# A change to a kernel

A Trainium2 kernel in raw Bass. Each change is traced through the code before it is run; then its result is given, and at the end why.

## The inputs

From the reference program:

~~~python
D_MODEL = 1024
BATCH = 1
SEQ = 1024
DEPTH = 1
MIX_WIDTH = D_MODEL
DA_HEADS = 4
DA_QK_DIM = 64
DA_V_DIM = 2 * DA_QK_DIM
DA_WIDTH = DA_HEADS * DA_V_DIM
Q_BLOCK = 128
ML_HEADS = 4
ML_QK_DIM = 64
ML_V_DIM = 128
ML_WIDTH = ML_HEADS * ML_V_DIM
ML_CONV = 4
ML_CHUNK = 64
FORGET_BIAS_LO = 3.0
FORGET_BIAS_HI = 6.0
REL_BUCKETS = 32
REL_MAX_DIST = 128
N_EXPERTS = 32
TOP_K = 4
D_FF = D_MODEL
SWIGLU_LIMIT = 7.0
SWIGLU_ALPHA = 1.702
MOE_BLOCK = 128
NORM_EPS = 1e-5
DA_Q_COLS = DA_HEADS * 2 * DA_QK_DIM
DA_K_COLS = DA_HEADS * 2 * DA_QK_DIM
DA_V_COLS = DA_WIDTH
ML_Q_COLS = ML_HEADS * ML_QK_DIM
ML_K_COLS = ML_HEADS * ML_QK_DIM
ML_V_COLS = ML_WIDTH
ML_O_COLS = ML_WIDTH
ML_GATE_COLS = 2 * ML_HEADS
IN_COLS = DA_Q_COLS + DA_K_COLS + DA_V_COLS + ML_Q_COLS + ML_K_COLS + ML_V_COLS + ML_O_COLS + ML_GATE_COLS
kernel_name = "hymba_diffattn_mlstm_moe_block"
_drawn_inputs = setup_inputs
def setup_inputs(seed: int = 0) -> dict:
    key = jax.random.key(seed)
    ks = jax.random.split(key, 24)
    def nrm(k, shape, s):
        return s * jax.random.normal(k, shape, jnp.float32)
    forget_b = jnp.linspace(FORGET_BIAS_LO, FORGET_BIAS_HI, ML_HEADS, dtype=jnp.float32)[None] + nrm(ks[10], (DEPTH, ML_HEADS), 0.1)
    input_b = nrm(ks[11], (DEPTH, ML_HEADS), 0.1)
    return {
        "x": jax.random.normal(ks[0], (BATCH, SEQ, D_MODEL), jnp.float32),
        "norm_attn_g": 1.0 + nrm(ks[1], (DEPTH, D_MODEL), 0.02),
        "w_in": nrm(ks[2], (DEPTH, D_MODEL, IN_COLS), D_MODEL ** -0.5),
        "rel_bias_table": nrm(ks[3], (REL_BUCKETS, DA_HEADS), 0.5),
        "lambda_q1": nrm(ks[4], (DEPTH, DA_QK_DIM), 0.1),
        "lambda_k1": nrm(ks[5], (DEPTH, DA_QK_DIM), 0.1),
        "lambda_q2": nrm(ks[6], (DEPTH, DA_QK_DIM), 0.1),
        "lambda_k2": nrm(ks[7], (DEPTH, DA_QK_DIM), 0.1),
        "diff_norm_g": 1.0 + nrm(ks[8], (DEPTH, DA_WIDTH), 0.02),
        "mlstm_conv_w": nrm(ks[9], (DEPTH, ML_CONV, ML_Q_COLS + ML_K_COLS), 0.5),
        "mlstm_conv_b": nrm(ks[12], (DEPTH, ML_Q_COLS + ML_K_COLS), 0.02),
        "mlstm_gate_b": jnp.concatenate([input_b, forget_b], axis=-1),
        "mlstm_o_b": nrm(ks[13], (DEPTH, ML_WIDTH), 0.1),
        "mlstm_norm_g": 1.0 + nrm(ks[14], (DEPTH, ML_WIDTH), 0.02),
        "w_out": nrm(ks[15], (DEPTH, MIX_WIDTH, D_MODEL), MIX_WIDTH ** -0.5),
        "norm_ffn_g": 1.0 + nrm(ks[16], (DEPTH, D_MODEL), 0.02),
        "router_w": nrm(ks[17], (DEPTH, D_MODEL, N_EXPERTS), D_MODEL ** -0.5),
        "router_b": nrm(ks[18], (DEPTH, N_EXPERTS), 0.01),
        "expert_w_gu": nrm(ks[19], (DEPTH, N_EXPERTS, D_MODEL, 2 * D_FF), D_MODEL ** -0.5),
        "expert_b_gu": nrm(ks[20], (DEPTH, N_EXPERTS, 2 * D_FF), 0.01),
        "expert_w_down": nrm(ks[21], (DEPTH, N_EXPERTS, D_FF, D_MODEL), D_FF ** -0.5),
        "expert_b_down": nrm(ks[22], (DEPTH, N_EXPERTS, D_MODEL), 0.01),
        "final_norm_g": 1.0 + nrm(ks[23], (D_MODEL,), 0.02),
    }
def setup_inputs(seed=0):
    import zlib
    import numpy as np
    out = dict(_drawn_inputs(seed))
    spreads = {}
    factors = {'expert_b_gu': 8.0, 'expert_b_down': 8.0, 'final_norm_g': 2.91}
    for name, (base, spread) in spreads.items():
        noise = np.random.default_rng([zlib.crc32(name.encode()), seed]).standard_normal(out[name].shape)
        drawn = base * np.exp(spread * noise) if base else spread * noise
        out[name] = __import__('jax').numpy.asarray(drawn.astype(out[name].dtype))
    for name, factor in factors.items():
        out[name] = (out[name] * factor).astype(out[name].dtype)
    return out
~~~

## The kernel

This version passes the check below. Parts that the changes do not touch are left out, as marked.

~~~python
import math
from contextlib import ExitStack
import numpy as np
import concourse.bass as bass
from concourse import mybir
F32 = mybir.dt.float32
I32 = mybir.dt.int32
U32 = mybir.dt.uint32
ALU = mybir.AluOpType
ACT = mybir.ActivationFunctionType
AX = mybir.AxisListType.X
P = 128
SEQ = 1024
D = 1024
NT = SEQ // P
KD = D // P
HALF = 512
DAH, DQ, DV = 4, 64, 128
# ... lines 19 to 24 left out
N_EXP, TOP_K, D_FF = 32, 4, 1024
NF = D_FF // P
LIMIT, ALPHA = 7.0, 1.702
ITEM = 256
LISTS = SEQ // P
# ... lines 30 to 43 left out
class Steps:
    def __init__(self, eng, sem):
        self.eng, self.sem, self.n, self.base = eng, sem, 0, 0
    def do(self, ins):
        self.n += 1
        ins.then_inc(self.sem, 1)
        self.eng.wait_ge(self.sem, self.base + self.n)
def build(nc, x, norm_attn_g, w_in, rel_bias_table, lambda_q1, lambda_k1, lambda_q2, lambda_k2,
# ... lines 52 to 63 left out
    list_dram = nc.dram_tensor("list_dram", [P * N_EXP * LISTS, 1], I32).ap()
    with ExitStack() as ctx:
        def sb(name, shape, dt=F32):
            return ctx.enter_context(nc.sbuf_tensor(name, shape, dt))
        def sem(name):
            return ctx.enter_context(nc.semaphore(name))
        PS = ctx.enter_context(nc.psum_tensor("PS", [P, 8, HALF], F32))
        def bank(b):
            return PS[:, b, :]
        def banks2(b):
            return PS[:, b:b + 2, :].rearrange("p b n -> p (b n)")
        unit = [sb(f"unit{i}", [P, 4128 if i == 0 else 4096]) for i in range(6)]
        pairA, pairB = sb("pairA", [P, 8192]), sb("pairB", [P, 8192])
        unit10, unit11 = sb("unit10", [P, 4096]), sb("unit11", [P, 4096])
        scratch = sb("scratch", [P, 1024])
        def kn(t, k=KD):
            return t.rearrange("p (k n) -> p k n", k=k)
        group_w = [kn(unit[i][:, 0:4096]) for i in (2, 3, 0, 1, 4, 5)]
        x_raw = kn(pairB[:, :])
        hT = kn(pairA[:, :])
# ... lines 84 to 115 left out
        mixT = kn(pairA[:, :])
        w_o = [kn(unit[5][:, :], 4), kn(unit[2][:, :], 4)]
        x1 = kn(pairB[:, :])
# ... lines 119 to 121 left out
        b_gu_rows = unit11[0:N_EXP, 2048:4096]
        chosen = scratch[:, :].rearrange("p (t c e) -> p t c e", t=NT, c=TOP_K)
        b_down = pairA[0:N_EXP, 6144:7168]
        g_allT = kn(pairA[0:N_EXP, 7168:8192])
# ... lines 126 to 131 left out
        xg = kn(pairA[:, 0:2048], 2)
        xT = kn(pairA[:, 2048:4096])
        actT = kn(pairA[:, 4096:6144])
        y_rows = kn(pairA[:, 6144:8192], 2)
# ... lines 136 to 142 left out
        y_in = [unit[i][:, 0:4096].rearrange("p (c d) -> p c d", c=TOP_K) for i in range(4)]
        gain_wide = unit11[:, 0:1024]
        out_sb = kn(unit11[:, 1024:4096], 3)
        ident, ones, before = sb("ident", [P, P]), sb("ones", [P, P]), sb("before", [P, P])
        vec = sb("vec", [P, V_ROWS])
        gd_scaled = sb("gd_scaled", [P, DAH])
        gate_bias = sb("gate_bias", [64, 1])
        neg_half = sb("neg_half", [P, NT])
        ssq, rstd = sb("ssq", [P, NT]), sb("rstd", [P, NT])
        table = sb("table", [REL_BUCKETS, DAH])
        lam = sb("lam", [P, 4])
        a_col, em_col = sb("a_col", [P, NT, MLH]), sb("em_col", [P, NT, MLH])
        small = sb("small", [P, 32])
        rw = sb("rw", [P, KD, N_EXP])
        rb_wide = sb("rb_wide", [P, N_EXP])
        lanes = sb("lanes", [P, N_EXP])
        lg, top8 = sb("lg", [P, N_EXP]), sb("top8", [P, 8])
        idx8 = sb("idx8", [P, 8], U32)
        idxf = sb("idxf", [P, NT, TOP_K])
        gate = sb("gate", [P, NT, TOP_K])
# ... lines 163 to 169 stand in the diff
        cur_x, cur_y = sb("cur_x", [P, 2], I32), sb("cur_y", [P, 2], I32)
        b_gu = sb("b_gu", [P, N_EXP, 2 * NF])
        cur_b = sb("cur_b", [P, 2 * NF])
        counts = sb("counts", [P, N_EXP])
        item_e, item_col, item_n = (sb(n, [1, ITEMS + 1], I32) for n in ("item_e", "item_col", "item_n"))
        n_items = sb("n_items", [1, 1], I32)
        x_in = [sem(f"x_in{t}") for t in range(NT)]
        group_in = [sem(f"group_in{g}") for g in range(6)]
        (small_in, consts, vec_ps, vec_ready, strip_ps, strip_row_ready, strip_out, strip_in, mean_sq,
         rstd_ready, x_scaled, x_turned, hT_ready, proj_done, proj_evac, conv_done, sig_done, qk_done,
         log_f_in, log_f_part, em_in, em_ready, rows_ready, cols_ps, cols_ready, wide_ps, wide_ready,
         dve_step, act_step, pool_step) = (sem(n) for n in (
# ... lines 182 to 186 left out
        (ml_s_done, ml_e_ready, ml_d_ready, ml_w_ready, ml_h_done, ml_h_read, ml_norm_ready, ml_turned,
         ml_mixed, da_logits, da_max, da_exp, da_a_ready, da_aT_ps, da_aT_ready, da_o_done, da_o_read,
         da_norm_ready, da_turned, da_mixed, w_out_in0, w_out_in1) = (sem(n) for n in (
             "ml_s_done", "ml_e_ready", "ml_d_ready", "ml_w_ready", "ml_h_done", "ml_h_read",
             "ml_norm_ready", "ml_turned", "ml_mixed", "da_logits", "da_max", "da_exp", "da_a_ready",
             "da_aT_ps", "da_aT_ready", "da_o_done", "da_o_read", "da_norm_ready", "da_turned", "da_mixed",
             "w_out_in0", "w_out_in1"))
# ... lines 194 to 206 stand in the diff
         sig_ready, act_ready, yT_ps, yT_evac, y_ps, y_evac, y_out, gain_in, y_sum, out_ready) = (
            sem(n) for n in (
                "cur_x_ready", "cur_y_ready", "cur_b_ready", "xg_in", "xT_ps", "xT_evac", "gu_done",
                "glu_read", "lin_read", "sig_ready", "act_ready", "yT_ps", "yT_evac", "y_ps", "y_evac", "y_out",
                "gain_in", "y_sum", "out_ready"))
        lam_ready, lam_exp, item_iotas, tail_step, b_gu_in, v_ones = (sem(n) for n in (
            "lam_ready", "lam_exp", "item_iotas", "tail_step", "b_gu_in", "v_ones"))
        gate_bias_clear, pool_waited, y_sent, strip_flipped, strip_ready = (sem(n) for n in (
            "gate_bias_clear", "pool_waited", "y_sent", "strip_flipped", "strip_ready"))
        y_back = [sem(f"y_back{i}") for i in range(4)]
        out_sent = [sem(f"out_sent{i}") for i in range(3)]
        def wide(ap, n):
            return ap.unsqueeze(len(ap.shape)).broadcast_to(list(ap.shape) + [n])
        def again(ap, n):
            return ap.unsqueeze(1).broadcast_to([ap.shape[0], n, ap.shape[1]])
# ... lines 222 to 232 left out
        da_units = [(t, h) for t in range(NT) for h in range(DAH)]
        da_groups = []
        for t, h in da_units:
            da_groups.append([list(range(j, min(j + 4, t + 1))) for j in range(0, t + 1, 4)])
# ... lines 237 to 239 left out
        def _(sp):
# ... lines 241 to 250 left out
            shifted = bass.AP(strip_dram.tensor, 0, [[1, P], [STRIP + 1, DAH], [1, SEQ]])
# ... lines 252 to 270 left out
            sp.dma_start(b_gu_rows, expert_b_gu.rearrange("l e f -> (l e) f")).then_inc(b_gu_in, 16)
# ... lines 272 to 276 left out
            sp.wait_ge(out_proj_done, NT)
# ... lines 278 to 280 left out
            sp.dma_start(b_down, expert_b_down.rearrange("l e d -> (l e) d")).then_inc(b_down_in, 16)
            sp.wait_ge(list_out, 16 * NT * TOP_K)
            sp.dma_start(y_idx[:, :], list_dram.rearrange("(p c) o -> p (c o)", p=P)).then_inc(list_in, 16)
# ... lines 284 to 292 left out
            sp.wait_ge(items_ready, 1)
            last = sp.value_load(n_items[0:1, 0:1], min_val=N_EXP, max_val=ITEMS)
            with sp.Fori(N_EXP, ITEMS) as i:
                with sp.If(i < last):
                    item_weights(i, sp.value_load(item_e[0:1, bass.ds(i, 1)], min_val=0, max_val=N_EXP - 1))
            sp.wait_ge(y_sent, last + 1)
            sp.dma_start(gain_wide, final_norm_g.partition_broadcast(P)).then_inc(gain_in, 16)
            for t in range(NT):
                if t >= 4:
                    sp.wait_ge(y_sum, t - 3)
                sp.dma_start(y_in[t % 4], y_dram[P * TOP_K * t:P * TOP_K * (t + 1), :]
                             .rearrange("(p c) d -> p c d", c=TOP_K)).then_inc(y_back[t % 4], 16)
# ... lines 305 to 313 left out
        def _(pool):
# ... lines 315 to 318 left out
            pool.memset(ones[:, :], 1.0).then_inc(consts, 1)
            step.do(pool.memset(ident[:, :], 0.0))
            pool.affine_select(out=ident[:, :], in_=ident[:, :], compare_op=ALU.not_equal, fill=1.0, base=0,
# ... lines 322 to 329 left out
            step.do(pool.memset(before[:, :], 1.0))
            pool.affine_select(out=before[:, :], in_=before[:, :], compare_op=ALU.is_gt, fill=0.0, base=0,
# ... lines 332 to 336 left out
            pool.iota(lanes[:, :], pattern=[[1, N_EXP]], base=0, channel_multiplier=0,
                      allow_small_or_imprecise_dtypes=True).then_inc(row_ids, 1)
            pool.iota(row_id[:, :, :], pattern=[[P * TOP_K, NT], [1, TOP_K]], base=0,
                      channel_multiplier=TOP_K).then_inc(row_ids, 1)
            step.do(pool.memset(y_idx[:, :], NO_ROW))
            pool.dma_start(list_dram.rearrange("(p c) o -> p (c o)", p=P), y_idx[:, :]).then_inc(list_clear, 16)
            pool.wait_ge(qk_done, 4)
            step.do(pool.memset(above, 0.0))
            pool.affine_select(out=above, in_=above, compare_op=ALU.is_ge, fill=1e4, base=0,
                               pattern=[[1, P]], channel_multiplier=-1).then_inc(consts, 1)
            for n in range(NT):
                pool.wait_ge(mean_sq, NT + n + 1)
                pool.tensor_tensor(small[:, 4:8], small[:, 0:4], neg_half[:, 0:4], ALU.pow).then_inc(rstd_ready, 1)
# ... lines 350 to 359 stand in the diff
            pool.wait_ge(b_gu_turned, 1)
            pool.iota(val_e, pattern=[[0, ROUNDS], [1, N_EXP]], base=0, channel_multiplier=0,
                      allow_small_or_imprecise_dtypes=True).then_inc(item_iotas, 1)
            pool.iota(val_c, pattern=[[2, ROUNDS], [LISTS, N_EXP]], base=2, channel_multiplier=0,
# ... lines 364 to 376 stand in the diff
                    pool.indirect_dma_start(
# ... lines 378 to 385 stand in the diff
            with pool.Fori(0, ITEMS) as i:
                with pool.If(i < last):
                    pool.wait_ge(cur_x_ready, i + 2)
                    pool.wait_ge(xT_ps, 4 * i + 4)
                    pool.sem_inc(pool_waited, 1)
# ... lines 391 to 393 left out
                    pool.sem_inc(pool_waited, 1)
                    for b in range(2):
                        pool.indirect_dma_start(
                            out=y_dram, out_offset=bass.IndirectOffsetOnAxis(ap=cur_y[:, b:b + 1], axis=0),
                            in_=y_rows[:, b, :], in_offset=None,
                            bounds_check=last_y, oob_is_err=False).then_inc(y_out, 16)
                    pool.wait_ge(y_out, 32 * i + 32)
                    pool.sem_inc(y_sent, 1)
# ... lines 402 to 407 left out
        def _(pe):
            pe.wait_ge(consts, 7)
            pe.wait_ge(small_in, 16 * N_SMALL)
            pe.transpose(bank(0)[:, 0:V_ROWS], vec_rows, ident[0:V_ROWS, 0:V_ROWS]).then_inc(vec_ps, 1)
# ... lines 412 to 414 left out
            def turn_x(t):
# ... lines 416 to 418 left out
                for k in range(KD):
                    ins = pe.transpose(bank(4 + 2 * (t % 2) + k // 4)[:, P * (k % 4):P * (k % 4) + P],
                                       x_raw[:, t, P * k:P * k + P], ident[:, :])
# ... lines 422 to 453 left out
            for n, row in enumerate((row_c, row_b)):
                for t in range(NT):
                    ins = pe.transpose(bank(4)[:, 32 * n + 4 * t:32 * n + 4 * t + 4], row[:, P * t:P * t + P],
                                       ident[0:MLH, 0:MLH])
# ... lines 458 to 491 left out
            def ml_turn(t):
                pe.wait_ge(ml_norm_ready, t + 1)
                pe.wait_ge(ml_mixed, t) if t else None
                for h in range(MLH):
                    ins = pe.transpose(bank(7)[:, P * h:P * h + P], ml_hr[:, h, :], ident[:, :])
# ... lines 497 to 500 left out
            ml_scores(0)
            for u in range(len(ml_units)):
                if u + 1 < len(ml_units):
                    ml_scores(u + 1)
                ml_sums(u)
# ... lines 506 to 512 stand in the diff
                    pe.wait_ge(ml_h_read, NT)
                for m in range(2):
                    if u:
                        pe.wait_ge(da_max, 2 * u - 1 + m)
                    for c in range(0, t + 1, 4):
                        w = P * min(4, t + 1 - c)
# ... lines 519 to 546 stand in the diff
                if t:
                    pe.wait_ge(da_mixed, t)
                for h in range(DAH):
                    ins = pe.transpose(bank(7)[:, P * h:P * h + P], da_o[:, h, :], ident[:, :])
                ins.then_inc(da_turned, 1)
# ... lines 552 to 557 stand in the diff
                    da_values(u - 2)
                    if u % DAH == 0 and u > DAH:
                        da_turn(u // DAH - 2)
            da_turn(NT - 1)
            def out_project(t):
                if t == 0:
                    pe.wait_ge(w_out_in0, 16)
                    pe.wait_ge(w_out_in1, 16)
                    pe.wait_ge(da_mixed, NT)
                if t >= 2:
                    pe.wait_ge(x1_ready, t - 1)
                for half in range(2):
                    for k in range(KD):
                        ins = pe.matmul(bank(2 * (t % 2) + half), mixT[:, k, P * t:P * t + P],
# ... lines 572 to 581 stand in the diff
                for k in range(KD):
                    ins = pe.transpose(bank(4 + k // 4)[:, P * (k % 4):P * (k % 4) + P],
# ... lines 584 to 589 stand in the diff
                for k in range(KD):
# ... lines 591 to 616 stand in the diff
                    pe.wait_ge(x1_full, t - 1)
                for half in range(2):
                    ins = pe.matmul(bank(2 * (t % 2) + half), g_allT[:, t, :],
                                    b_down[:, HALF * half:HALF * half + HALF], start=True, stop=True)
                ins.then_inc(down_bias_done, 1)
            def turn_rows(i):
                pe.wait_ge(xg_in, 32 * i + 32)
                for q in range(4):
                    for k in range(2):
                        for b in range(2):
                            ins = pe.transpose(bank(2 + q)[:, 256 * k + P * b:256 * k + P * b + P],
                                               xg[:, b, P * (2 * q + k):P * (2 * q + k) + P], ident[:, :])
# ... lines 629 to 638 left out
            pe.wait_ge(x1_full, NT)
            turn_rows(0)
            pe.sem_inc(yT_ps, 1)
            pe.sem_inc(y_ps, 1)
            pe.wait_ge(items_ready, 1)
# ... lines 644 to 646 left out
            with pe.Fori(0, ITEMS) as i:
                with pe.If(i < last):
                    n = pe.snap(n_next, min_val=0, max_val=SEQ)
                    pe.wait_ge(xT_evac, 4 * i + 4)
                    def gate_up(w):
                        for j in range(NF):
# ... lines 653 to 661 left out
                    def down(w):
                        pe.wait_ge(act_ready, 8 * i + 2 + NF - 2)
                        for m in range(KD):
# ... lines 665 to 667 left out
                            for k in range(NF):
                                if m == 0 and k >= NF - 2:
                                    pe.wait_ge(act_ready, 8 * i + 2 + k + 1)
                                ins = pe.matmul(bank(6 + m % 2)[:, 0:w],
                                                down_w[m // 2][:, k, P * (m % 2):P * (m % 2) + P],
                                                actT[:, k, 0:w], start=(k == 0), stop=(k == NF - 1))
# ... lines 674 to 680 left out
                    pe.load(n_next, item_n[0:1, bass.ds(i + 1, 1)])
                    pe.wait_ge(xT_evac, 4 * i + 8)
                    for q in range(4):
                        pe.wait_ge(yT_evac, 8 * i + 6 + 4 * (q % 2))
                        for m in range(4):
                            ins = pe.transpose(bank(2 + q)[:, P * m:P * m + P],
                                               yT[:, 4 * (q % 2) + m, P * (q // 2):P * (q // 2) + P], ident[:, :])
                        ins.then_inc(y_ps, 1)
        @block.scalar
        def _(act):
# ... lines 691 to 711 left out
            for half in range(2):
                act.activation(strip_row[:, HALF * half:HALF * half + HALF], bank(1 + half)[0:DAH, :],
                               ACT.Copy).then_inc(strip_row_ready, 1)
            for o, (kind, a, b) in enumerate(outs):
# ... lines 716 to 719 left out
                if kind == QKM:
                    ins = act.activation(ml_raw[:, b, cols], bank(o % 4), ACT.Copy)
# ... lines 722 to 724 left out
                elif kind == Q:
                    if (a, b) == (0, 0):
                        act.wait_ge(strip_out, 16)
                    ins = act.activation(da_q[:, b, cols], bank(o % 4), ACT.Copy, scale=DQ ** -0.5)
                elif kind == K:
                    ins = act.activation(da_k[:, b, cols], bank(o % 4), ACT.Copy)
                elif kind == V:
# ... lines 732 to 734 left out
                    ins = act.activation(da_v[:, b, :], bank(o % 4), ACT.Copy)
                elif kind == MV:
                    ins = act.activation(ml_v[:, b, :, 0:DV], kn(bank(o % 4), MLH), ACT.Copy)
# ... lines 738 to 741 left out
                if o + 1 == after_group[GATE]:
# ... lines 743 to 745 left out
                    act.activation(row_a, row_a, ACT.Ln, bias=ones[0:MLH, 0:1]).then_inc(log_f_part, 1)
# ... lines 747 to 750 left out
                if o + 1 == after_group[K]:
# ... lines 752 to 754 left out
                    for n in range(8):
                        act.wait_ge(wide_ps, n + 1)
                        act.activation(m_wide[:, n // 2, HALF * (n % 2):HALF * (n % 2) + HALF], bank(6 + n % 2),
                                       ACT.Copy).then_inc(wide_ready, 1)
            for n in range(8):
                act.wait_ge(strip_flipped, n + 1)
                act.activation(strip[:, n // 2, HALF * (n % 2):HALF * (n % 2) + HALF], bank(6 + n % 2),
                               ACT.Copy).then_inc(strip_ready, 1)
# ... lines 763 to 776 left out
            def da_exps(u):
                t, h = da_units[u]
                w = P * (t + 1)
                for m in range(2):
                    act.wait_ge(da_max, 2 * u + m + 1)
                    p = prob[u % 3][m][:, 0:w]
                    act.activation(p, p, ACT.Exp, bias=small[:, 8 + 4 * (u % 2) + m:9 + 4 * (u % 2) + m],
# ... lines 784 to 796 stand in the diff
                    if t:
                        act.wait_ge(da_turned, t)
                    act.activation(da_o, kn(bank(6), DAH), ACT.Copy).then_inc(da_o_read, 1)
            for t in range(NT):
# ... lines 801 to 806 stand in the diff
            act.sem_inc(y_sent, 1)
            act.wait_ge(items_ready, 1)
            last = act.value_load(n_items[0:1, 0:1], min_val=N_EXP, max_val=ITEMS)
            with act.Fori(0, ITEMS) as i:
                with act.If(i < last):
                    act.wait_ge(cur_b_ready, i + 1)
                    for j in range(NF):
                        act.wait_ge(gu_done, 8 * i + j + 1)
                        act.wait_ge(act_ready, 8 * i + j + 1)
                        act.activation(lin_b[:, j % 2, :], bank(j % 2)[:, 256:512], ACT.Identity,
                                       bias=cur_b[:, NF + j:NF + j + 1]).then_inc(lin_read, 1)
# ... lines 818 to 821 left out
                    for m in range(KD):
                        act.wait_ge(yT_ps, 8 * i + m + 2)
                        act.activation(yT[:, m, :], bank(6 + m % 2)[:, 0:ITEM], ACT.Copy).then_inc(yT_evac, 1)
                    act.wait_ge(y_sent, i + 1)
                    for q in range(4):
                        act.wait_ge(y_ps, 4 * i + q + 2)
                        act.activation(y_rows[:, q // 2, HALF * (q % 2):HALF * (q % 2) + HALF], bank(2 + q),
                                       ACT.Copy).then_inc(y_evac, 1)
        @block.vector
        def _(dve):
            step = Steps(dve, dve_step)
            junk = unit11[:, 2560:3584]
            def square_sum(t, src):
                step.do(dve.tensor_tensor_reduce(junk, src[:, t, :], src[:, t, :],
                                                 1.0, 0.0, ALU.mult, ALU.add, ssq[:, t:t + 1]))
                dve.tensor_scalar(ssq[:, t:t + 1], ssq[:, t:t + 1], 1.0 / D, EPS, ALU.mult, ALU.add).then_inc(mean_sq, 1)
# ... lines 838 to 856 left out
            for n in range(2):
                step.do(dve.tensor_tensor_reduce(lam_in[:, 2 * n, :], lam_in[:, 2 * n, :], lam_in[:, 2 * n + 1, :], 1.0, 0.0,
                                                 ALU.mult, ALU.add, lam[:, n:n + 1]))
# ... lines 860 to 871 left out
            running(row_b, row_a, ALU.add)
# ... lines 873 to 875 left out
            dve.tensor_tensor(row_b, row_b, row_a, ALU.add).then_inc(em_in, 1)
            dve.wait_ge(proj_evac, after_group[GATE])
            for m in range(4):
                def tap(n):
                    return vec[:, V_CW + 4 * n + m:V_CW + 4 * n + m + 1]
                step.do(dve.tensor_scalar(ml_qk[:, m, :], ml_raw[:, m, :], tap(3), vec[:, V_CB + m:V_CB + m + 1],
                                          ALU.mult, ALU.add))
                for s in range(1, 4):
                    ins = dve.scalar_tensor_tensor(out=ml_qk[:, m, s:], in0=ml_raw[:, m, :SEQ - s], scalar=tap(3 - s),
                                                   in1=ml_qk[:, m, s:], op0=ALU.mult, op1=ALU.add)
# ... lines 886 to 902 left out
            def head_mean_square(src, sq):
                step.do(dve.tensor_tensor(sq, src, src, ALU.mult))
                step.do(dve.tensor_reduce(small[:, 0:4], sq, AX, ALU.add))
                dve.tensor_scalar(small[:, 0:4], small[:, 0:4], 1.0 / DV, EPS, ALU.mult, ALU.add).then_inc(mean_sq, 1)
# ... lines 907 to 952 left out
            def da_softmax_in(u):
                t, h = da_units[u]
# ... lines 955 to 958 left out
                if u >= 3:
                    dve.wait_ge(da_aT_ps, sum(len(x) for x in da_groups[:u - 2]))
                for m in range(2):
                    dve.wait_ge(da_logits, 2 * u + m + 1)
                    step.do(dve.tensor_tensor_reduce(prob[u % 3][m][:, 0:w], banks2(2 * m)[:, 0:w],
                                                     strip[:, h, SEQ - w:SEQ], 1.0, 3 * MASKED, ALU.add, ALU.max,
# ... lines 965 to 967 left out
            def da_combine(u):
                t, h = da_units[u]
# ... lines 970 to 978 left out
                dve.scalar_tensor_tensor(out=p0, in0=p0, scalar=small[:, 20:21], in1=p1, op0=ALU.mult,
                                         op1=ALU.add).then_inc(da_a_ready, 1)
# ... lines 981 to 991 left out
            for u in range(1, len(da_units) + 1):
                da_combine(u - 1)
                if u < len(da_units):
# ... lines 995 to 1002 left out
            def residual(t):
                dve.wait_ge(out_proj_done, t + 1)
                dve.wait_ge(x_again_in[t % 2], 16 * (t // 2 + 1))
                dve.tensor_tensor(x1[:, t, :], banks2(2 * (t % 2)), x_again[:, t % 2, :], ALU.add).then_inc(x1_ready, 1)
                dve.wait_ge(x1_ready, t + 1)
                if t >= 2:
                    dve.wait_ge(h2_out[t % 2], 16 * (t // 2))
                step.do(dve.tensor_tensor_reduce(h2[:, t % 2, :], x1[:, t, :], x1[:, t, :], 1.0, 0.0, ALU.mult, ALU.add,
                                                 ssq[:, t:t + 1]))
                dve.tensor_scalar(ssq[:, t:t + 1], ssq[:, t:t + 1], 1.0 / D, EPS, ALU.mult, ALU.add).then_inc(mean_sq, 1)
                dve.wait_ge(rstd_ready, 3 * NT + t + 1)
                dve.tensor_scalar(h2[:, t % 2, :], x1[:, t, :], rstd[:, t:t + 1], None, ALU.mult).then_inc(h2_ready, 1)
# ... lines 1015 to 1018 left out
            def choose(t):
                dve.wait_ge(logits_done, t + 1)
                if t == 0:
                    dve.wait_ge(row_ids, 2)
                step.do(dve.tensor_tensor(lg[:, :], bank(6)[:, 0:N_EXP], rb_wide[:, :], ALU.add))
                step.do(dve.max(top8[:, :], lg[:, :]))
                step.do(dve.max_index(idx8[:, :], top8[:, :], lg[:, :]))
                step.do(dve.tensor_copy(idxf[:, t, :], idx8[:, 0:TOP_K]))
                dve.tensor_scalar(small[:, 16:17], top8[:, 0:1], -1.0, None, ALU.mult).then_inc(top_ready, 1)
                for c in range(TOP_K):
                    ins = dve.tensor_scalar(chosen[:, t, c, :], lanes[:, :], idxf[:, t, c:c + 1], None, ALU.is_equal)
                step.do(ins)
                step.do(dve.tensor_reduce(mask[:, t, :], chosen[:, t, :, :].rearrange("p c e -> p e c"), AX, ALU.add))
                dve.wait_ge(gate_exp, t + 1)
                step.do(dve.reciprocal(small[:, 18:19], small[:, 17:18]))
                step.do(dve.tensor_scalar(gate[:, t, :], gate[:, t, :], small[:, 18:19], None, ALU.mult))
                step.do(dve.tensor_scalar(g_all[:, t, :], chosen[:, t, 0, :], gate[:, t, 0:1], None, ALU.mult))
                for c in range(1, TOP_K):
                    ins = dve.scalar_tensor_tensor(out=g_all[:, t, :], in0=chosen[:, t, c, :], scalar=gate[:, t, c:c + 1],
                                                   in1=g_all[:, t, :], op0=ALU.mult, op1=ALU.add)
# ... lines 1039 to 1070 stand in the diff
                dve.tensor_scalar(flag[:, N_EXP * r:N_EXP * (r + 1)], counts[0:1, :], float(ITEM * (r + 1)), None,
                                  ALU.is_gt)
                ins = dve.tensor_scalar(val_n[:, N_EXP * r:N_EXP * (r + 1)], counts[0:1, :],
                                        float(-ITEM * (r + 1)), None, ALU.add)
            step.do(ins)
            step.do(dve.tensor_copy(pos, flag))
            src, dst, s = pos, pos2, 1
            while s < N:
                dve.tensor_tensor(dst[:, s:], src[:, s:], src[:, :N - s], ALU.add)
                step.do(dve.tensor_copy(dst[:, 0:s], src[:, 0:s]))
                src, dst, s = dst, src, 2 * s
            step.do(dve.tensor_tensor(eq, again(src, MAX_EXTRA), order, ALU.is_equal))
            step.do(dve.tensor_tensor(eq, eq, again(flag, MAX_EXTRA), ALU.mult))
            dve.tensor_copy(item_e[0:1, 0:N_EXP], lanes[0:1, :])
            dve.tensor_scalar(item_col[0:1, 0:N_EXP], lanes[0:1, :], float(LISTS), None, ALU.mult)
            dve.tensor_copy(item_n[0:1, 0:N_EXP], counts[0:1, :])
            for i, (val, tab) in enumerate(((val_e, item_e), (val_c, item_col), (val_n, item_n))):
                step.do(dve.tensor_tensor(pick_v, eq, again(val, MAX_EXTRA), ALU.mult))
                step.do(dve.tensor_reduce(got[:, 16 * i:16 * i + MAX_EXTRA], pick_v, AX, ALU.add))
# ... lines 1090 to 1104 stand in the diff
                    dve.tensor_tensor(xT[:, 2 * q:2 * q + 2, :], kn(bank(2 + q), 2),
                                      wide(vec[:, V_GF + 2 * q:V_GF + 2 * q + 2], ITEM), ALU.mult).then_inc(xT_evac, 1)
            take_xT(0)
            dve.sem_inc(glu_read, 2)
            dve.sem_inc(act_ready, 2)
            per_item = NF * 2
            start = step.n
            with dve.Fori(0, ITEMS) as i:
                with dve.If(i < last):
                    step.base, step.n = start + per_item * i, 0
                    e = dve.value_load(item_e[0:1, bass.ds(i, 1)], min_val=0, max_val=N_EXP - 1)
                    col = dve.value_load(item_col[0:1, bass.ds(i, 1)], min_val=0, max_val=N_EXP * LISTS - 2)
                    nxt = dve.value_load(item_col[0:1, bass.ds(i + 1, 1)], min_val=0, max_val=N_EXP * LISTS - 2)
                    dve.wait_ge(lin_read, 8 * i + 2)
                    dve.tensor_copy(cur_b[:, :], b_gu[:, bass.ds(e, 1), :]).then_inc(cur_b_ready, 1)
                    dve.wait_ge(xg_in, 32 * i + 32)
                    dve.tensor_copy(cur_x[:, :], x_idx[:, bass.ds(nxt, 2)]).then_inc(cur_x_ready, 1)
                    dve.wait_ge(cur_b_ready, i + 1)
                    dve.wait_ge(yT_ps, 8 * i + 1)
                    for j in range(NF):
                        dve.wait_ge(lin_read, 8 * i + j + 3)
                        dve.tensor_scalar(glu_t[:, j % 2, :], bank(j % 2)[:, 0:256], cur_b[:, j:j + 1], LIMIT,
                                          ALU.add, ALU.min).then_inc(glu_read, 1)
# ... lines 1128 to 1131 left out
                        dve.scalar_tensor_tensor(out=actT[:, j, :], in0=lin_c[:, j % 2, :], scalar=1.0,
                                                 in1=glu_s[:, j % 2, :], op0=ALU.add, op1=ALU.mult).then_inc(act_ready, 1)
                    take_xT(i + 1)
                    dve.wait_ge(y_sent, i + 1)
                    dve.tensor_copy(cur_y[:, :], y_idx[:, bass.ds(col, 2)]).then_inc(cur_y_ready, 1)
# ... lines 1137 to 1140 left out
            for t in range(NT):
                dve.wait_ge(y_back[t % 4], 16 * (t // 4 + 1))
                for c in range(TOP_K):
                    ins = dve.scalar_tensor_tensor(out=x1[:, t, :], in0=y_in[t % 4][:, c, :], scalar=gate[:, t, c:c + 1],
                                                   in1=x1[:, t, :], op0=ALU.mult, op1=ALU.add)
                    if c < TOP_K - 1:
# ... lines 1147 to 1151 left out
                tail.do(dve.tensor_tensor_reduce(out_sb[:, t % 3, :], x1[:, t, :], x1[:, t, :], 1.0, 0.0,
                                                 ALU.mult, ALU.add, ssq[:, t:t + 1]))
                dve.tensor_scalar(ssq[:, t:t + 1], ssq[:, t:t + 1], 1.0 / D, EPS, ALU.mult, ALU.add).then_inc(mean_sq, 1)
                dve.wait_ge(rstd_ready, 4 * NT + t + 1)
                dve.scalar_tensor_tensor(out=out_sb[:, t % 3, :], in0=x1[:, t, :], scalar=rstd[:, t:t + 1],
# ... lines 1157 to 1174 left out
~~~

## The check

Each version is built for the chip and then run in the instruction-level simulator with its race detector on. The run must end, and the outputs must be finite and agree with the reference within bounds. A version can fail by a data race, a semaphore race, a deadlock, NaN or inf, wrong values, a read of memory that it has not written, or a refusal by the build. The simulator fills memory that was never written with NaN and refuses most reads of bytes that still belong to an earlier tile.

## Change 1, to the kernel above

~~~diff
--- before.py
+++ after.py
@@ -163,7 +163,7 @@
         mask = sb("mask", [P, NT, N_EXP])
         g_all = sb("g_all", [P, NT, N_EXP])
         slot = sb("slot", [P, NT, TOP_K])
-        slot_i, slot_lo = sb("slot_i", [P, NT, TOP_K], I32), sb("slot_lo", [P, NT, TOP_K], I32)
+        slot_i, slot_lo, slot_hi = (sb(n, [P, NT, TOP_K], I32) for n in ("slot_i", "slot_lo", "slot_hi"))
         where = sb("where", [P, NT, TOP_K], I32)
         row_id = sb("row_id", [P, NT, TOP_K], I32)
         y_idx, x_idx = sb("y_idx", [P, N_EXP * LISTS], I32), sb("x_idx", [P, N_EXP * LISTS], I32)
@@ -194,13 +194,13 @@
         x_again_in = [sem(f"x_again_in{i}") for i in range(2)]
         h2_out = [sem(f"h2_out{i}") for i in range(2)]
         (out_proj_done, x1_ready, h2_ready, h2_turned, h2T_ready, logits_done, top_ready, gate_exp,
-         chosen_ready, pos_ps, slots_ready, where_ready, list_clear, list_out, list_in, g_turned,
+         chosen_ready, pos_ps, place_read, where_ready, list_clear, list_out, list_in, g_turned,
          g_allT_ready, down_bias_done, x1_full, b_gu_turned, b_gu_ready, b_down_in, items_ready,
-         moe_clear, row_ids) = (sem(n) for n in (
+         x_idx_ready, row_ids) = (sem(n) for n in (
              "out_proj_done", "x1_ready", "h2_ready", "h2_turned", "h2T_ready", "logits_done", "top_ready",
-             "gate_exp", "chosen_ready", "pos_ps", "slots_ready", "where_ready", "list_clear", "list_out",
+             "gate_exp", "chosen_ready", "pos_ps", "place_read", "where_ready", "list_clear", "list_out",
              "list_in", "g_turned", "g_allT_ready", "down_bias_done", "x1_full", "b_gu_turned",
-             "b_gu_ready", "b_down_in", "items_ready", "moe_clear", "row_ids"))
+             "b_gu_ready", "b_down_in", "items_ready", "x_idx_ready", "row_ids"))
         gu_in = [sem(f"gu_in{c}") for c in range(4)]
         down_in = [sem(f"down_in{c}") for c in range(4)]
         (cur_x_ready, cur_y_ready, cur_b_ready, xg_in, xT_ps, xT_evac, gu_done, glu_read, lin_read,
@@ -350,10 +350,24 @@
             for n in range(NT):
                 pool.wait_ge(mean_sq, 2 * NT + n + 1)
                 pool.tensor_tensor(small[:, 4:8], small[:, 0:4], neg_half[:, 0:4], ALU.pow).then_inc(rstd_ready, 1)
-            for t in range(NT):
+            def x1_rstd(t):
                 pool.wait_ge(mean_sq, 3 * NT + t + 1)
                 pool.tensor_tensor(rstd[:, t:t + 1], ssq[:, t:t + 1], neg_half[:, 0:1],
                                    ALU.pow).then_inc(rstd_ready, 1)
+            def to_lists(t):
+                pool.wait_ge(where_ready, t + 1)
+                pool.sem_inc(pool_waited, 1)
+                for c in range(TOP_K):
+                    pool.indirect_dma_start(
+                        out=list_dram, out_offset=bass.IndirectOffsetOnAxis(ap=where[:, t, c:c + 1], axis=0),
+                        in_=row_id[:, t, c:c + 1], in_offset=None).then_inc(list_out, 16)
+            pool.wait_ge(list_clear, 16)
+            x1_rstd(0)
+            x1_rstd(1)
+            for t in range(2, NT):
+                x1_rstd(t)
+                to_lists(t - 2)
+            to_lists(NT - 2)
             for i in range(2):
                 pool.wait_ge(h2_out[i], 16 * NT // 2)
             pool.wait_ge(logits_done, NT)
@@ -364,13 +378,7 @@
                       allow_small_or_imprecise_dtypes=True).then_inc(item_iotas, 1)
             pool.iota(order, pattern=[[1, MAX_EXTRA], [0, ROUNDS * N_EXP]], base=1, channel_multiplier=0,
                       allow_small_or_imprecise_dtypes=True).then_inc(item_iotas, 1)
-            pool.wait_ge(list_clear, 16)
-            pool.wait_ge(where_ready, 1)
-            for t in range(NT):
-                for c in range(TOP_K):
-                    pool.indirect_dma_start(
-                        out=list_dram, out_offset=bass.IndirectOffsetOnAxis(ap=where[:, t, c:c + 1], axis=0),
-                        in_=row_id[:, t, c:c + 1], in_offset=None).then_inc(list_out, 16)
+            to_lists(NT - 1)
             last_x, last_y = pool.to_reg(SEQ - 1), pool.to_reg(SEQ * TOP_K - 1)
             def gather(i):
                 for b in range(2):
@@ -378,8 +386,9 @@
                         out=xg[:, b, :], out_offset=None, in_=h2_dram,
                         in_offset=bass.IndirectOffsetOnAxis(ap=cur_x[:, b:b + 1], axis=0),
                         bounds_check=last_x, oob_is_err=False).then_inc(xg_in, 16)
-            pool.wait_ge(moe_clear, 1)
+            pool.wait_ge(out_proj_done, NT)
             pool.wait_ge(cur_x_ready, 1)
+            pool.sem_inc(pool_waited, 1)
             gather(0)
             pool.wait_ge(items_ready, 1)
             last = pool.value_load(n_items[0:1, 0:1], min_val=N_EXP, max_val=ITEMS)
@@ -506,7 +515,6 @@
                 for t in range(NT - 1):
                     if u == ml_tile_end[t] + 2:
                         ml_turn(t)
-            turned = [0]
             def da_logit(u):
                 t, h = da_units[u]
                 if u == 0:
@@ -519,28 +527,28 @@
                         ins = pe.matmul(bank(2 * m + c // 4)[:, 0:w], da_q[64 * m:64 * m + 64, h, P * t:P * t + P],
                                         da_k[64 * m:64 * m + 64, h, P * c:P * c + w], start=True, stop=True)
                     ins.then_inc(da_logits, 1)
-            def da_values(u):
-                t, h = da_units[u]
+            da_first = [sum(len(x) for x in da_groups[:u]) for u in range(len(da_units))]
+            def da_turn_weights(u):
                 pe.wait_ge(da_a_ready, u + 1)
-                first = turned[0]
                 for n, js in enumerate(da_groups[u]):
-                    g = first + n
+                    g = da_first[u] + n
                     if g >= 2:
                         pe.wait_ge(da_aT_ready, g - 1)
                     for i, j in enumerate(js):
                         ins = pe.transpose(bank(4 + g % 2)[:, P * i:P * i + P], prob[u % 3][0][:, P * j:P * j + P],
                                            ident[:, :])
                     ins.then_inc(da_aT_ps, 1)
+            def da_values(u):
+                t, h = da_units[u]
                 if h == 0 and t >= 1:
                     pe.wait_ge(da_o_read, t)
                 for n, js in enumerate(da_groups[u]):
-                    g = first + n
+                    g = da_first[u] + n
                     pe.wait_ge(da_aT_ready, g + 1)
                     for i, j in enumerate(js):
                         ins = pe.matmul(bank(6)[:, P * h:P * h + P], probT[:, g % 2, P * i:P * i + P],
                                         da_v[:, j, P * h:P * h + P], start=(j == 0), stop=(j == t))
                 ins.then_inc(da_o_done, 1)
-                turned[0] += len(da_groups[u])
             def da_turn(t):
                 pe.wait_ge(da_norm_ready, t + 1)
                 pe.wait_ge(ml_mixed, NT)
@@ -552,6 +560,8 @@
             da_logit(0)
             ml_turn(NT - 1)
             for u in range(1, len(da_units) + 2):
+                if u >= 2:
+                    da_turn_weights(u - 2)
                 if u < len(da_units):
                     da_logit(u)
                 if u >= 2:
@@ -572,10 +582,7 @@
                                         w_o[k // 4][:, k % 4, HALF * half:HALF * half + HALF],
                                         start=(k == 0), stop=(k == KD - 1))
                 ins.then_inc(out_proj_done, 1)
-            out_project(0)
-            for t in range(NT):
-                if t + 1 < NT:
-                    out_project(t + 1)
+            def turn_h2(t):
                 pe.wait_ge(h2_ready, t + 1)
                 if t:
                     pe.wait_ge(h2T_ready, 2 * t)
@@ -584,6 +591,7 @@
                                        h2[:, t % 2, P * k:P * k + P], ident[:, :])
                     if k % 4 == 3:
                         ins.then_inc(h2_turned, 1)
+            def route(t):
                 pe.wait_ge(h2T_ready, 2 * t + 2)
                 if t:
                     pe.wait_ge(top_ready, t)
@@ -591,26 +599,42 @@
                     ins = pe.matmul(bank(6)[:, 0:N_EXP], h2T[t % 2][:, k, :], rw[:, k, :],
                                     start=(k == 0), stop=(k == KD - 1))
                 ins.then_inc(logits_done, 1)
-            pe.wait_ge(b_gu_in, 16)
-            pe.wait_ge(x1_ready, NT)
-            for f in range(2 * NF):
-                ins = pe.transpose(bank(0)[:, 32 * f:32 * f + 32], b_gu_rows[:, P * f:P * f + P],
-                                   ident[0:N_EXP, 0:N_EXP])
-            ins.then_inc(b_gu_turned, 1)
-            pe.wait_ge(chosen_ready, NT)
+            def place(t):
+                pe.wait_ge(chosen_ready, t + 1)
+                if t:
+                    pe.wait_ge(place_read, t)
+                for s in range(t + 1):
+                    ins = pe.matmul(bank(7)[:, 0:N_EXP], (before if s == t else ones)[:, :], mask[:, s, :],
+                                    start=(s == 0), stop=(s == t))
+                if t == NT - 1:
+                    for s in range(NT):
+                        ins = pe.matmul(bank(7)[:, N_EXP:2 * N_EXP], ones[:, :], mask[:, s, :],
+                                        start=(s == 0), stop=(s == NT - 1))
+                ins.then_inc(pos_ps, 1)
+            out_project(0)
+            out_project(1)
             for t in range(NT):
-                for s in range(t + 1):
-                    pe.matmul(bank(7)[:, 32 * t:32 * t + 32], (before if s == t else ones)[:, :], mask[:, s, :],
-                              start=(s == 0), stop=(s == t))
-            for s in range(NT):
-                ins = pe.matmul(bank(7)[:, 256:288], ones[:, :], mask[:, s, :], start=(s == 0), stop=(s == NT - 1))
-            ins.then_inc(pos_ps, 1)
+                turn_h2(t)
+                if t + 2 < NT:
+                    out_project(t + 2)
+                if t == NT - 2:
+                    pe.wait_ge(b_gu_in, 16)
+                    pe.wait_ge(x1_ready, NT - 1)
+                    for f in range(2 * NF):
+                        ins = pe.transpose(bank(0)[:, 32 * f:32 * f + 32], b_gu_rows[:, P * f:P * f + P],
+                                           ident[0:N_EXP, 0:N_EXP])
+                    ins.then_inc(b_gu_turned, 1)
+                route(t)
+                if t:
+                    place(t - 1)
+            place(NT - 1)
             for t in range(NT):
                 ins = pe.transpose(bank(4 + t // 4)[0:N_EXP, P * (t % 4):P * (t % 4) + P], g_all[:, t, :],
                                    ident[:, :])
             ins.then_inc(g_turned, 1)
             pe.wait_ge(g_allT_ready, 2)
             pe.wait_ge(b_down_in, 16)
+            pe.wait_ge(x1_ready, NT)
             pe.wait_ge(b_gu_ready, 1)
             for t in range(NT):
                 if t >= 2:
@@ -784,13 +808,13 @@
                                    accum_out=small[:, 10 + 4 * (u % 2) + m:11 + 4 * (u % 2) + m]).then_inc(da_exp, 1)
             g = 0
             for u in range(len(da_units) + 2):
-                if u < len(da_units):
-                    da_exps(u)
                 for js in (da_groups[u - 2] if u >= 2 else ()):
                     act.wait_ge(da_aT_ps, g + 1)
                     w = P * len(js)
                     act.activation(probT[:, g % 2, 0:w], bank(4 + g % 2)[:, 0:w], ACT.Copy).then_inc(da_aT_ready, 1)
                     g += 1
+                if u < len(da_units):
+                    da_exps(u)
                 if u % DAH == 1 and u > DAH:
                     t = u // DAH - 1
                     act.wait_ge(da_o_done, DAH * t + DAH)
@@ -801,6 +825,11 @@
                 act.wait_ge(top_ready, t + 1)
                 act.activation(gate[:, t, :], top8[:, 0:TOP_K], ACT.Exp, bias=small[:, 16:17],
                                accum_out=small[:, 17:18]).then_inc(gate_exp, 1)
+            act.wait_ge(g_turned, 1)
+            act.wait_ge(out_proj_done, NT)
+            for b in range(2):
+                act.activation(g_allT[:, 4 * b:4 * b + 4, :], kn(bank(4 + b)[0:N_EXP, :], 4),
+                               ACT.Copy).then_inc(g_allT_ready, 1)
             act.sem_inc(yT_evac, 2)
             act.sem_inc(y_evac, 1)
             act.sem_inc(lin_read, 2)
@@ -1039,32 +1068,41 @@
                     if c < TOP_K - 1:
                         step.do(ins)
                 ins.then_inc(chosen_ready, 1)
+            def slots(t):
+                dve.wait_ge(pos_ps, t + 1)
+                if t == NT - 1:
+                    step.do(dve.tensor_copy(counts[:, :], bank(7)[:, N_EXP:2 * N_EXP]))
+                dve.tensor_tensor(chosen[:, t, :, :], chosen[:, t, :, :], again(bank(7)[:, 0:N_EXP], TOP_K),
+                                  ALU.mult).then_inc(place_read, 1)
+                dve.wait_ge(place_read, t + 1)
+                step.do(dve.tensor_reduce(slot[:, t, :], chosen[:, t, :, :], AX, ALU.add))
+                step.do(dve.tensor_copy(slot_i[:, t, :], slot[:, t, :]))
+                dve.tensor_scalar(slot_lo[:, t, :], slot_i[:, t, :], P - 1, 8, ALU.bitwise_and, ALU.logical_shift_left)
+                step.do(dve.tensor_scalar(slot_hi[:, t, :], slot_i[:, t, :], 7, None, ALU.logical_shift_right))
+                step.do(dve.tensor_tensor(slot[:, t, :], slot_hi[:, t, :], slot_lo[:, t, :], ALU.add))
+                dve.scalar_tensor_tensor(out=where[:, t, :], in0=idxf[:, t, :], scalar=float(LISTS), in1=slot[:, t, :],
+                                         op0=ALU.mult, op1=ALU.add).then_inc(where_ready, 1)
+            def add_down_bias(t):
+                dve.wait_ge(down_bias_done, t + 1)
+                dve.tensor_tensor(x1[:, t, :], x1[:, t, :], banks2(2 * (t % 2)), ALU.add).then_inc(x1_full, 1)
             residual(0)
             for t in range(NT):
                 if t + 1 < NT:
                     residual(t + 1)
                 choose(t)
-            dve.wait_ge(b_gu_turned, 1)
-            dve.tensor_copy(b_gu[:, :, :].rearrange("p e f -> p f e"),
-                            bank(0).rearrange("p (f e) -> p f e", e=N_EXP)).then_inc(b_gu_ready, 1)
-            dve.wait_ge(pos_ps, 1)
-            step.do(dve.tensor_copy(counts[:, :], bank(7)[:, 256:288]))
-            for t in range(NT):
-                step.do(dve.tensor_tensor(chosen[:, t, :, :], chosen[:, t, :, :],
-                                          again(bank(7)[:, 32 * t:32 * t + 32], TOP_K), ALU.mult))
-                step.do(dve.tensor_reduce(slot[:, t, :], chosen[:, t, :, :], AX, ALU.add))
-            step.do(dve.tensor_copy(slot_i[:, :, :], slot[:, :, :]))
-            step.do(dve.tensor_scalar(slot_lo[:, :, :], slot_i[:, :, :], P - 1, 8, ALU.bitwise_and, ALU.logical_shift_left))
-            step.do(dve.tensor_scalar(slot_i[:, :, :], slot_i[:, :, :], 7, None, ALU.logical_shift_right))
-            step.do(dve.tensor_tensor(slot[:, :, :], slot_i[:, :, :], slot_lo[:, :, :], ALU.add))
-            dve.scalar_tensor_tensor(out=where[:, :, :], in0=idxf[:, :, :], scalar=float(LISTS), in1=slot[:, :, :],
-                                     op0=ALU.mult, op1=ALU.add).then_inc(where_ready, 1)
-            dve.wait_ge(g_turned, 1)
-            for b in range(2):
-                dve.tensor_copy(g_allT[:, 4 * b:4 * b + 4, :], kn(bank(4 + b)[0:N_EXP, :], 4)).then_inc(g_allT_ready, 1)
-            for t in range(NT):
-                dve.wait_ge(down_bias_done, t + 1)
-                dve.tensor_tensor(x1[:, t, :], x1[:, t, :], banks2(2 * (t % 2)), ALU.add).then_inc(x1_full, 1)
+                if t:
+                    slots(t - 1)
+                if t == NT - 2:
+                    dve.wait_ge(b_gu_turned, 1)
+                    dve.tensor_copy(b_gu[:, :, :].rearrange("p e f -> p f e"),
+                                    bank(0).rearrange("p (f e) -> p f e", e=N_EXP)).then_inc(b_gu_ready, 1)
+            slots(NT - 1)
+            for t in range(NT // 2):
+                add_down_bias(t)
+            dve.wait_ge(list_in, 16)
+            dve.tensor_scalar(x_idx[:, :], y_idx[:, :], 2, None, ALU.logical_shift_right).then_inc(x_idx_ready, 1)
+            dve.wait_ge(x_idx_ready, 1)
+            dve.tensor_copy(cur_x[:, :], x_idx[:, 0:2]).then_inc(cur_x_ready, 1)
             R, N = ROUNDS, ROUNDS * N_EXP
             dve.wait_ge(item_iotas, 3)
             for r in range(R):
@@ -1090,15 +1128,10 @@
                 dve.tensor_copy(tab[0:1, N_EXP:N_EXP + MAX_EXTRA], got[:, 16 * i:16 * i + MAX_EXTRA])
                 dve.memset(tab[0:1, ITEMS:ITEMS + 1], 0)
             dve.tensor_scalar(n_items[:, :], src[:, N - 1:N], float(N_EXP), None, ALU.add).then_inc(items_ready, 1)
-            dve.wait_ge(list_in, 16)
-            step.do(dve.tensor_scalar(x_idx[:, :], y_idx[:, :], 2, None, ALU.logical_shift_right))
-            dve.memset(pairA[:, 0:2048], 0.0)
-            dve.memset(PS[:, 0:4, :], 0.0)
-            step.do(dve.memset(PS[:, 4:8, :], 0.0))
-            dve.sem_inc(moe_clear, 1)
+            for t in range(NT // 2, NT):
+                add_down_bias(t)
             dve.wait_ge(items_ready, 1)
             last = dve.value_load(n_items[0:1, 0:1], min_val=N_EXP, max_val=ITEMS)
-            dve.tensor_copy(cur_x[:, :], x_idx[:, 0:2]).then_inc(cur_x_ready, 1)
             def take_xT(i):
                 for q in range(4):
                     dve.wait_ge(xT_ps, 4 * i + q + 1)
~~~

### Trace

1. Hunks in order.
   - SBUF: adds `slot_hi` [P,8,4] I32.
   - Semaphores: `slots_ready` becomes `place_read`, `moe_clear` becomes `x_idx_ready`; the count is unchanged.
   - Pool: list scatters per tile (`to_lists`), interleaved with `x1_rstd`; the first gather waits on `out_proj_done` instead of `moe_clear`.
   - PE: `da_values` is split (banks 4, 5, 6). `out_project` runs two tiles ahead, the b_gu transposes move to t=6, and `place(t)` uses bank 7 columns 0:32, and 32:64 at the end.
   - ACT: probT copies come before `da_exps`; it takes over the g_allT copies from banks 4/5.
   - DVE: `slots(t)` per tile, `add_down_bias` in halves, x_idx and cur_x before the item tables; the memsets of pairA[:,0:2048] and all of PSUM are gone.

2. Space. Units 98432 + pairs 65536 + unit10/11 32768 + scratch 4096 = 200832. The matrices `ident`, `ones`, `before` add 1536: 202368. The small tensors up to `lanes`, `lg`, `top8`, `idx8`, `idxf`, `gate` add about 2300 without `vec`; `mask` and `g_all` 2048; seven slot-type tensors (slot_hi among them) at most 768; y_idx/x_idx 2048; b_gu 2048; cur_b, counts, items and cursors about 800. That comes to about 212350 plus `vec`. V_ROWS is left out; the vectors named suggest about 48 rows, 192 bytes. The Trainium skill's SBUF page gives about 208 KiB usable, 212992 bytes. The growth is 128 bytes and the sum is narrowly inside, but an exact total cannot be formed.

3. Attention split. PE at trip u: turn(u-2), logit(u), values(u-2). Does ACT overwrite probT[g%2] while values of g-2 still read it? ACT waits `da_aT_ps, g + 1`; that transpose is issued after values(u-3), and the tensor-engine page says matmuls complete in program order. A unit has at most two groups, which take different slots. `da_first` gives the same g as the old running count.

4. Deadlock there? Trip 2: turn(0) needs `da_a_ready` 1, from combine(0), which needs exps(0) of ACT trip 0. logit(2) needs `da_max` 3 and 4 from the softmax of unit 1, whose logits came at PE trip 1. ACT trip 2 copies unit 0, then does exps(2). Trip 5: turn(3) needs combine(3), values(3) needs the copies at the head of ACT trip 5. Last, trip 33: turn(31), values(31). Every wait points to an earlier trip or to an earlier place in the same trip. DVE's `da_aT_ps` wait for unit u covers units through u-3, turned at trip u-1.

5. Projection order: out0, out1, turn0, out2, route0; turn1, out3, route1, place0. Can residual(2) overwrite h2[0] before turn0 has read it? It waits `out_proj_done` 3, and out2 is issued behind turn0, so that closes. out2 reuses banks 0/1 after `x1_ready` 1, in which residual(0) has read them. The h2T copies sit in left-out lines, evidently inside residual. On that reading residual(t+1) needs turn(t+1), which PE reaches after place(t-1); place(t-1) needs choose(t-1), already past on DVE.

6. Bank 7. place(1) waits `place_read` 1, incremented by the multiply that reads columns 0:32. At t=7 the totals go to 32:64; their start flag clears bits, not data, and group 0:32 is complete. slots(7) waits `pos_ps` 8, copies counts under step, then multiplies. PE cannot overtake: place(t) waits `place_read` t, from slots(t-1), which follows choose(t) on DVE and needs only place(t-1).

7. b_gu at t=6: `x1_ready` 7 means residual(6), the last user of banks 0/1 (tile 7 uses 2/3), has read them. The copy is at DVE trip 6; it waits `b_gu_turned`, issued before route(6), so no cycle. The down bias waits `x1_ready` NT and `b_gu_ready` 1 before reusing banks 0-3.

8. DVE arithmetic in slots: reduce and slot_i are stepped; slot_lo is unwaited but slot_hi behind it is stepped on a strict FIFO engine. The operations and dtypes are the former ones, and slot_hi removes the in-place shift.

9. Pool. After x1_rstd(t) it waits `where_ready` t-1, from slots(t-2) at DVE trip t-1. That trip starts with residual(t), which needs x1_rstd(t), already issued. At t=2: where_ready 1, slots(0), trip 1. At t=7: slots(5), trip 6. Then slots(6); then slots(7) after the iotas, whose `logits_done` and `b_gu_turned` need no later Pool work. row_id is ordered by DVE's `row_ids` wait before where_ready, the clear by `list_clear` 16. SP's `list_out` count of 512 equals 8*4*16.

10. g_allT on ACT: `g_turned` orders banks 4/5, and `out_proj_done` NT orders the mixT reads of pairA 7168:8192. PE's transposes into banks 4/5 follow route(7), which waited h2T_ready 16, so DVE is finished there. Shapes [32,4,128] agree on both sides.

11. x_idx: DVE waits `list_in`, shifts, waits `x_idx_ready`, copies cur_x. Pool needs cur_x_ready 1 and `out_proj_done` NT. Does gather(0) race with the item tables it may now overlap in time? The buffers of `eq`, `pos`, `pick_v` are declared in left-out lines; xg is pairA[:,0:2048], and no printed line puts a table there.

12. The removed clears. Rows with NO_ROW are skipped by the bounds check, so xg keeps old bytes. Are they NaN? pairA[:,0:2048] is mixT k=0,1, wholly written, since out_project reads all of mixT. Those tokens are finite garbage, occupy their own columns, and their y rows are dropped by `bounds_check=last_y`.

13. PSUM: with w below 256, DVE and ACT read stale columns. Banks 0/1 hold full 512-column down-bias results. Bank 6 was filled by the four heads of da_values, bank 7 by da_turn's four transposes. Banks 2-5 are rewritten in full by turn_rows. All finite; the identity transposes keep garbage in its own rows. Order: PE waits `x1_full` NT and `g_allT_ready` 2 before reuse, and DVE's bank 6/7 reads precede those x1_full increments.

14. DVE halves: tiles 0-3 need only down_bias 4, whose PE waits reach x1_full 2; tiles 4-7 come after the tables. PE just holds at `x1_full` meanwhile, and list_in does not depend on PE's later work. No cycle.

15. No fault follows from the printed lines. The riskiest new access is the read of uncleared xg and PSUM columns, closed by the full prior writes of mixT and of banks 0, 1, 6, 7. What remains uncertain is the tight SBUF total and the hidden table buffers. The forecast is a pass.

Verdict before the run: it passes the check (chance of passing: 77 in 100).

### Result

The version passed the check.

## Why change 1 passed

A near version failed with a data race:

~~~text
PsumBankConflict: PSUM bank conflict (core 0): PE WRITE(PS) and the earlier DVE READ(PS) both use PSUM bank 0, partitions 0-31, and nothing orders them: the earlier instruction is DVE instruction #887 and engine PE is only synchronized with DVE instructions through #880.
Prior Instruction I-9063 : DVE TensorCopy wait:S[b_gu_turned]>=1 out=[dt.float32@b_gu_set:[[512, 128], [1, 16], [16, 32]]] in=[dt.float32@PS_set:[[4096, 128], [1, 512]]]  update:S[b_gu_ready]++1
[cut]
~~~

From that version to this one:

~~~diff
--- before.py
+++ after.py
@@ -636,4 +636,5 @@
             pe.wait_ge(b_down_in, 16)
             pe.wait_ge(x1_ready, NT)
+            pe.wait_ge(b_gu_ready, 1)
             for t in range(NT):
                 if t >= 2:
@@ -1092,7 +1093,8 @@
                 if t:
                     slots(t - 1)
-            dve.wait_ge(b_gu_turned, 1)
-            dve.tensor_copy(b_gu[:, :, :].rearrange("p e f -> p f e"),
-                            bank(0).rearrange("p (f e) -> p f e", e=N_EXP)).then_inc(b_gu_ready, 1)
+                if t == NT - 2:
+                    dve.wait_ge(b_gu_turned, 1)
+                    dve.tensor_copy(b_gu[:, :, :].rearrange("p e f -> p f e"),
+                                    bank(0).rearrange("p (f e) -> p f e", e=N_EXP)).then_inc(b_gu_ready, 1)
             slots(NT - 1)
             for t in range(NT // 2):
~~~

The easiest break is bank 0. It holds the transposed b_gu rows that DVE copies out, and PE later overwrites it with the down-bias product. `pe.wait_ge(b_gu_ready, 1)` before that product keeps it right: the increment rides on the DVE copy itself.

The near version lacked that line, and its copy stood after the DVE loop, behind `slots(NT - 2)`. Its message names that copy, #887, as the read. PE was synchronized only through #880. Counting back over the printed `slots` body (where, add, slot_hi, slot_lo, slot_i, reduce), #880 is likely the `place_read` multiply that `place(NT - 1)` waits for. The PE write is likely the first down-bias matmul; the message does not print it.

In the passing version the copy also precedes `choose(NT - 1)`, whose `chosen_ready` PE awaits in `place(NT - 1)`. So each edit may suffice alone; not run. The deciding rule is in the message and in the Trainium skill's PSUM page: two engines on one bank and quadrant must be ordered. `x1_ready` NT cannot do it, since residual(7) precedes the copy. The kernel before the change already had the `b_gu_ready` wait.

On a chip. No chip run of this version is shown, and a pass in the simulator leaves that open.

The trace in hindsight. The forecast was right. Step 7 decided it: "The down bias waits `x1_ready` NT and `b_gu_ready` 1 before reusing banks 0-3" is the edge that the near version lacks, though step 15 named the reads of xg and PSUM columns that are no longer cleared as riskiest instead.

One count is false. Step 2 says "seven slot-type tensors (slot_hi among them) at most 768"; there are six (slot, slot_i, slot_lo, slot_hi, where, row_id), at 128 bytes each, which is 768.

Step 2's `vec` size is a guess, and steps 5, 10 and 11 rest on left-out lines for the h2T copies and the table buffers. The pass settles that the build finds space, the schedule ends, no race is reported, and dropping the clears brings no failing value in this run.

To carry over. When a PSUM evacuation is moved among an engine's other work, find the semaphore incremented by that read, or by a later compute instruction of its engine, which the bank's next writer awaits; a wait on an earlier instruction of the reader does not cover it.
